# A change to a kernel

A Trainium2 kernel in raw Bass. Each change is traced through the code before it is run; then its result is given, and at the end why.

## The inputs

From the reference program:

~~~python
D_MODEL = 1024
BATCH = 1
SEQ = 256
DEPTH = 2
D_NSA = 512
D_LRU = 512
D_CONV = 512
D_MIX = D_NSA + D_LRU + D_CONV
HEAD_DIM = 64
N_HEADS = D_NSA // HEAD_DIM
N_KV = 2
N_REP = N_HEADS // N_KV
KV_W = N_KV * HEAD_DIM
L_CMP = 32
S_CMP = 16
CMP_HIDDEN = 256
L_SLC = 64
K_SEL = 16
WINDOW = 512
Q_BLOCK = 128
N_BRANCH = 3
ROPE_THETA = 10000.0
LRU_BLOCKS = 8
LRU_BLOCK_W = D_LRU // LRU_BLOCKS
LRU_CONV = 4
LRU_C = 8.0
CONV_K = 31
EPS = 1e-6
NEG = -1e30
FORCE = 1e4
COL_SIZES = (D_NSA, KV_W, KV_W, KV_W, KV_W, KV_W, KV_W, N_HEADS * N_BRANCH,
             D_NSA, D_LRU, D_LRU, D_CONV, D_CONV, D_CONV)
N_IN = D_NSA * 2 + KV_W * 6 + N_HEADS * N_BRANCH + D_LRU * 2 + D_CONV * 3
DEPTH_2 = 1
GRID_W = 64
CTX_LEN = 256
N_MOD = 6
MLA_HEADS = 4
MLA_Q_RANK = 256
MLA_KV_RANK = 128
MLA_NOPE = 128
MLA_ROPE = 64
MLA_V = 128
MLA_QK = MLA_NOPE + MLA_ROPE
ROPE_AXIS = MLA_ROPE // 2
ROPE_BASE = 10000.0
ML_HEADS = 4
ML_QK = 64
ML_V = 128
ML_CHUNK = 64
CONV_W = 3
PEER_HEADS = 8
def setup_inputs(seed=0):
    out = dict(first_inputs(seed))
    for name, value in second_inputs(seed + 1).items():
        if name != "x":
            out[name + "_2"] = value
    return out
def setup_inputs(seed=0):
    import zlib
    import numpy as np
    out = dict(_drawn_inputs(seed))
    spreads = {}
    factors = {'norm_g': 3.872,
     'b_gate': 8.0,
     'cmp_pos': 8.0,
     'lru_b_a': 8.0,
     'lru_b_i': 8.0,
     'conv_dw_b': 3.957,
     'conv_ln_g': 6.725,
     'conv_ln_b': 7.409,
     'final_g': 2.676,
     'b_ada_2': 5.685,
     'g_norm1_2': 8.0,
     'g_cq_2': 8.0,
     'g_ckv_2': 8.0,
     'g_qn_2': 8.0,
     'g_kn_2': 8.0,
     'b_igate_2': 64.0,
     'g_mlstm_2': 64.0,
     'g_norm2_2': 29.051}
    for name, (base, spread) in spreads.items():
        noise = np.random.default_rng([zlib.crc32(name.encode()), seed]).standard_normal(out[name].shape)
        drawn = base * np.exp(spread * noise) if base else spread * noise
        out[name] = __import__('jax').numpy.asarray(drawn.astype(out[name].dtype))
    for name, factor in factors.items():
        out[name] = (out[name] * factor).astype(out[name].dtype)
    return out
~~~

## The kernel

This version passes the check below. Parts that the changes do not touch are left out, as marked.

~~~python
from contextlib import ExitStack
import numpy as np
import concourse.bass as bass
from concourse import mybir
F32 = mybir.dt.float32
I32 = mybir.dt.int32
U32 = mybir.dt.uint32
ALU = mybir.AluOpType
ACT = mybir.ActivationFunctionType
AX = mybir.AxisListType
MUL, ADD, SUB, MAX, MIN = ALU.mult, ALU.add, ALU.subtract, ALU.max, ALU.min
P = 128
T = 256
NT = T // P
D = 1024
KT = D // P
DEPTH = 2
# ... lines 18 to 22 left out
FT = WIDE // P
# ... lines 24 to 29 left out
MLA_H, NOPE, ROPE2, MLA_V = 4, 128, 64, 128
# ... lines 31 to 39 left out
SIDE = 32
PEER_H, N_KEYS, TOPK = 8, 128, 16
SLOTS = PEER_H * TOPK
ROW_DW, ROW_LC, ROW_LCB, ROW_BA, ROW_BI, ROW_DWB, ROW_LNG, ROW_LNB, ROW_LAM, N_ROWS = (
# ... lines 44 to 49 left out
    parts = {}
# ... lines 51 to 60 left out
    half = ROPE2 // 4
# ... lines 62 to 68 left out
    at, where = 0, {}
# ... lines 70 to 115 left out
    def at(self, name, *key):
        return self.sem(name), self.counted[(name, *key)] if self.counted else 1
class Runs:
# ... lines 119 to 121 left out
    def wait_ge(self, sem, value):
        if self.met.get(sem.name, 0) < value:
            self.engine.wait_ge(sem, value)
            self.met[sem.name] = value
# ... lines 126 to 128 left out
    def mark(self, ins, tell=None):
# ... lines 130 to 132 left out
    def mm(self, out, lhsT, rhs, start=True, stop=True, tell=None, **kw):
        ins = self.engine.matmul(out, lhsT, rhs, start=start, stop=stop, **kw)
        if tell:
            self.mark(ins, tell)
    def turn(self, out, a, ident, tell=None):
# ... lines 138 to 141 left out
    def tt(self, out, a, b, op, tell=None, settled=True):
# ... lines 143 to 145 left out
    def ts(self, out, a, s1, op0, s2=None, op1=None, tell=None, settled=True):
        if settled:
            self.settle()
        if s2 is None:
            return self.mark(self.engine.tensor_scalar(out, a, s1, None, op0), tell)
        return self.mark(self.engine.tensor_scalar(out, a, s1, s2, op0, op1), tell)
    def stt(self, out, a, s, b, op0, op1, tell=None, settled=True):
# ... lines 153 to 155 left out
    def copy(self, out, a, tell=None, settled=True):
# ... lines 157 to 159 left out
    def inverse(self, out, a, tell=None):
        self.settle()
        return self.mark(self.engine.reciprocal(out, a), tell)
    def total(self, out, a, op, tell=None):
        self.settle()
        return self.mark(self.engine.tensor_reduce(out, a, AX.X, op), tell)
    def fill(self, out, value, tell=None):
        return self.mark(self.engine.memset(out, value), tell)
    def scan(self, out, a, b, init, op0, op1, tell=None, settled=True):
# ... lines 169 to 171 left out
    def with_total(self, out, a, b, scale, init, op0, op1, total, tell=None):
# ... lines 173 to 175 left out
    def f(self, out, a, func, tell=None, **kw):
        self.settle()
        return self.mark(self.engine.activation(out, a, func, **kw), tell)
    def copy(self, out, a, tell=None):
# ... lines 180 to 182 left out
    def tt(self, out, a, b, op, tell=None):
        self.settle()
        return self.mark(self.engine.tensor_tensor(out, a, b, op), tell)
    def copy(self, out, a, tell=None):
# ... lines 187 to 211 left out
    def tile(self, *key):
        return self.tiles[self.where(key)]
    def filled(self, *key):
        return (f"bank{self.where(key)}_filled", *key)
    def emptied(self, *key):
        return (f"bank{self.where(key)}_emptied", *key)
class Core:
    def __init__(self, nc, counted):
        self.nc = nc
        ev = self.events = Events(nc, counted)
        self.at = ev.at
# ... lines 223 to 226 left out
        self.sp = Sync(ev, nc.sync, "sp_done")
        tiles = [nc.alloc_psum_tensor(f"bank{i}", [P, 512], F32)[:] for i in range(8)]
        self.banks = Banks(ev, self.pe, tiles)
        self.held = tiles[4:]
    def full(self, *key):
        return self.at(*self.banks.filled(*key))
    def taken(self, *key):
        return self.at(*self.banks.emptied(*key))
# ... lines 235 to 240 left out
def condition_memory(nc, stack):
    def tile(name, shape, dt=F32):
        return stack.enter_context(nc.sbuf_tensor("cond_" + name, shape, dt))[:]
    return {name: tile(name, shape) for name, shape in (
        ("rows", [R_END, P]), ("vec", [P, R_END]), ("sT", [P, KT, SIDE]), ("mod", [P, 48, 2]), ("mod_rows", [P, 512]))}
def first_memory(nc, stack, cond):
    def tile(name, shape, dt=F32):
        return stack.enter_context(nc.sbuf_tensor(name, shape, dt))[:]
    m = {"weights": [tile(f"weights{i}", [P, 4096]) for i in range(4)], "cond": cond}
# ... lines 250 to 310 left out
    for half in range(2):
# ... lines 312 to 321 left out
    pe, at, take, filled = c.pe, c.at, c.banks.take, c.banks.filled
    ident, hT, mixT, cond = K["ident"], m["hT"], m["mixT"], m["cond"]
# ... lines 324 to 332 left out
    def by_token(name, tt, n=WIDE, l=l):
# ... lines 334 to 409 left out
        for half in range(2):
# ... lines 411 to 423 left out
        for half in range(2):
# ... lines 425 to 491 left out
    def mix_out(key, parts, tt, n):
        bank = take(key, l, tt, n)
        for i in parts:
            view, landed = weight(m, l, f"out{i}")
            pe.wait_ge(*at(*landed))
            for k in range(4):
                pe.mm(bank[:, :], mixT[:, 4 * i + k, tt * P:tt * P + P], view[:, k, n * 512:n * 512 + 512],
                      start=(i, k) == (parts[0], 0), stop=(i, k) == (parts[-1], 3),
                      tell=filled(key, l, tt, n) if (i, k) == (parts[-1], 3) else None)
# ... lines 501 to 553 left out
    for step in range(STEPS):
# ... lines 555 to 589 left out
    sp, this = c.sp, slice(l, l + 1)
# ... lines 591 to 611 left out
    sp, rows = c.sp, m["cond"]["rows"]
# ... lines 613 to 618 left out
    sp, rows, one = c.sp, m["rows"], slice(l, l + 1)
# ... lines 620 to 631 left out
    sp, at, one = c.sp, c.at, slice(l, l + 1)
# ... lines 633 to 649 left out
    sp, at = c.sp, c.at
# ... lines 651 to 686 left out
    dve.inverse(out, out, tell=tell)
def first_vector_start(c, m, K):
    dve, at = c.dve, c.at
# ... lines 690 to 693 left out
    dve, at = c.dve, c.at
# ... lines 695 to 703 left out
    for tt in range(NT):
# ... lines 705 to 708 left out
    for part in (part1, part2, part3):
# ... lines 710 to 719 left out
def h_filled(c, m, l, tt):
    dve = c.dve
    for half in range(2):
        dve.wait_ge(*c.full("xT", l, tt, half))
        for k in range(4):
            kt = 4 * half + k
            dve.ts(m["hT"][:, kt, tt * P:tt * P + P], c.banks.tile("xT", l, tt, half)[:, k * P:k * P + P],
                   m["gT"][:, kt:kt + 1], MUL, tell=c.banks.emptied("xT", l, tt, half) if k == 3 else None,
                   settled=False)
# ... lines 729 to 732 left out
def first_vector(c, m, K, x, l):
    dve, at, emptied = c.dve, c.at, c.banks.emptied
    tile, full = c.banks.tile, c.full
    hT, vec, mixT, cond = m["hT"], m["vec"], m["mixT"], m["cond"]
    fa, fb, fc, fd, conv, xc = m["fa"], m["fb"], m["fc"], m["fd"], m["conv"], m["xc"]
    ubuf, lbuf = m["ubuf"], m["lbuf"]
    def taps(out, src, row_w, row_b, first, end, tell=None):
        dve.settle()
        step = {}
        for j in range(first, end):
            for ch in range(FT):
                to = tell if (j, ch) == (end - 1, FT - 1) else None
# ... lines 745 to 753 left out
        taps(conv, ubuf, ROW_DW, ROW_DWB, first, end, tell=("conv_done", l) if end == DW_TAPS else None)
# ... lines 755 to 758 left out
    def rotate(tt, out, src, g, i, bank_tell=None, tell=None):
# ... lines 760 to 770 left out
        dve.tt(v2, a, s4, MUL, tell=bank_tell)
# ... lines 772 to 774 left out
    def queries(tt, l=l):
        dve.wait_ge(*full("q", l, tt))
        rotate(tt, qr[:, tt, :].rearrange("p (i g d) -> p g i d", g=KV, d=HD), one_head(tile("q", l, tt)[:, :]), KV, REP,
               emptied("q", l, tt), ("q_rotated", l, tt))
    def compressed_rotated(tt, l=l):
# ... lines 780 to 800 left out
    if l == 0:
        slots = [m["sc"][:, i * 2 * FT:(i + 1) * 2 * FT] for i in range(6)]
        lam, size = vec[:, :, ROW_LAM:ROW_LAM + DEPTH], slots[0].rearrange("p (c l) -> p c l", l=DEPTH)
# ... lines 804 to 823 left out
        dve.ts(sT, sT, 0.5, MUL, tell=("sT_ready", 0))
# ... lines 825 to 830 left out
    for tt in range(NT):
# ... lines 832 to 853 left out
    taps(xc, lbuf, ROW_LC, ROW_LCB, 0, LRU_TAPS, tell=("xc_ready", l))
# ... lines 855 to 874 left out
        dve.tt(pc, pc, wide(mc.unsqueeze(2), [P, HEADS, CMP_PAD]), SUB, tell=("c_shifted", l, u))
# ... lines 876 to 903 left out
        for part in range(2):
# ... lines 905 to 942 left out
        dve.tt(conv, conv, wide(mean.unsqueeze(1), [P, FT, T]), SUB, tell=("conv_centred", l))
# ... lines 944 to 946 left out
        dve.inverse(inv, inv, tell=("conv_inverse", l))
# ... lines 948 to 956 left out
        dve.stt(act, act, 1.0, conv, ADD, MUL, tell=("conv_act_ready", l))
# ... lines 958 to 961 left out
    def add_out(key, tt, n):
        dve.wait_ge(*full(key, l, tt, n))
        part = x[:, tt, n * 512:n * 512 + 512]
        dve.tt(part, tile(key, l, tt, n)[:, :], part, ADD, tell=emptied(key, l, tt, n), settled=False)
    def modulation(j):
        a = LAYER_ADA[l][j]
        dve.wait_ge(*full("mod", l, j))
        bias = wide(cond["vec"][:, R_ADA + 4 * a:R_ADA + 4 * a + 4].unsqueeze(2), [P, 4, 2])
        dve.tt(cond["mod"][:, 4 * a:4 * a + 4, :], tile("mod", l, j)[:, 0:8].rearrange("p (n a) -> p n a", a=2), bias, ADD,
               tell=emptied("mod", l, j))
# ... lines 972 to 1002 left out
        elif step in TAPS_AT and step != 3:
# ... lines 1004 to 1012 left out
    for step in range(STEPS):
# ... lines 1014 to 1038 left out
def first_scalar(c, m, x, l):
    act, at, emptied = c.act, c.at, c.banks.emptied
    tile, full = c.banks.tile, c.full
# ... lines 1042 to 1044 left out
    half, neg = (m["sc"][:, i * 2 * FT:(i + 1) * 2 * FT].rearrange("p (c l) -> p c l", l=DEPTH)[:, :, l] for i in range(2))
# ... lines 1046 to 1099 left out
    def lru_gates():
        act.wait_ge(*at("vec_halved", l))
        for i, (dst, row) in enumerate(((fa, ROW_BA), (fc, ROW_BI))):
            for ch in range(0, FT, 2):
                act.wait_ge(*full("lru_gate", l, i, ch))
                for e in range(2):
                    act.f(dst[:, ch + e, :], tile("lru_gate", l, i, ch)[:, e * T:e * T + T], ACT.Tanh, scale=0.5,
                          bias=vec[:, ch + e, row:row + 1], tell=emptied("lru_gate", l, i, ch) if e else None)
# ... lines 1108 to 1113 left out
        act.f(fd, fd, ACT.Sqrt, tell=("lru_root", l))
    def modulation(j):
        act.wait_ge(*full("ada", l, j))
        if j:
            act.wait_ge(*full("mod", l, j - 1))
        elif l:
            act.wait_ge(*full("mod", l - 1, 3))
# ... lines 1121 to 1158 left out
    for step in range(STEPS):
# ... lines 1160 to 1185 left out
SOURCES = [[(0, 1, 2), (0, 1, 2, 3)], [(0, 1, 2, 3), (0, 1, 3)]]
# ... lines 1187 to 1191 left out
def second_memory(nc, stack):
    def tile(name, shape, dt=F32):
        return stack.enter_context(nc.sbuf_tensor("e_" + name, shape, dt))[:]
# ... lines 1195 to 1205 left out
def mix_memory(nc, stack, second, cond):
    def tile(name, shape, dt=F32):
        return stack.enter_context(nc.sbuf_tensor("m_" + name, shape, dt))[:]
    m = dict(cond, gt2=second["gt2"])
    first, later = {}, {}
# ... lines 1211 to 1214 left out
        first[name] = tile(name + "0", shape)
    for name, shape in (("W", [P, 1, 2, TILES, P]), ("mixT", [P, KT, P]), ("o_gate", [P, ML_H * ML_V]),
                        ("qnT", [P, MLA_H, P]), ("hn", [P, ML_H, 2, ML_V + 1]), ("masked", [P, 1, 2, P])):
        later[name] = tile(name + "1", shape)
# ... lines 1219 to 1262 left out
def mix_tensor(c, m, K):
    pe, at, take, filled = c.pe, c.at, c.banks.take, c.banks.filled
# ... lines 1265 to 1327 left out
    def queries(i):
        view, landed = mix_weight(m, "uq")
        for half in range(2):
            bank = take("uq", i, half)
            pe.wait_ge(*at(*landed))
            for k in range(2):
                pe.mm(bank[:, 0:2 * QK], m["cqT"][:, k, i * P:i * P + P], view[:, k, half * 2 * QK:half * 2 * QK + 2 * QK],
                      start=k == 0, stop=k == 1, tell=filled("uq", i, half) if k else None)
    def keys_values(i):
        view, landed = mix_weight(m, "ukv")
        for half in range(2):
# ... lines 1339 to 1362 left out
    for n in range(len(HEAD_WORK) + 1):
        if n < len(HEAD_WORK):
            kind, i, _ = HEAD_WORK[n]
            if kind == "uq":
                queries(i)
# ... lines 1368 to 1371 left out
        for work in HEAD_FILL[n]:
            fill(*work)
# ... lines 1374 to 1382 left out
    for h in range(MLA_H):
        if h + 1 < MLA_H:
# ... lines 1385 to 1387 left out
        for work in TILE_FILL.get(h, ()):
            fill(*work)
        tile.att_turned(h)
# ... lines 1391 to 1400 stand in the diff
        self.c, self.m, self.K, self.tt, self.s = c, m, K, tt, m["tile"][tt]
        self.values, self.out = c.banks.tiles[(4, 6)[tt]], c.banks.tiles[6:8]
    def att_scores(self, h):
        c, m, tt = self.c, self.m, self.tt
        bank = c.banks.take("att_scores", tt, h)
        side, cols = slice((h % 2) * ROPE2, (h % 2) * ROPE2 + ROPE2), slice(tt * P, tt * P + P)
        c.pe.mm(bank[:, :], self.s["qnT"][:, h, :], m["knT"][:, h, :], start=True, stop=False)
        c.pe.mm(bank[:, :], m["qrT"][side, h // 2, cols], m["krT"][side, h // 2, :], start=False, stop=True,
                tell=c.banks.filled("att_scores", tt, h))
    def att_turned(self, h):
        c, tt, p_sb = self.c, self.tt, self.s["p_sb"]
# ... lines 1412 to 1416 left out
    def att_values(self, h):
        c, tt, PT = self.c, self.tt, self.s["PT"]
        c.pe.wait_ge(*c.taken("att_turned", tt, h))
        if h == 0 and tt:
            c.banks.leave(6)
        for ch in range(TILES):
            c.pe.mm(self.values[:, h * P:h * P + P], PT[:, h % PT.shape[1], ch * P:ch * P + P], self.m["vm"][:, ch, h, :],
                    start=ch == 0, stop=ch == TILES - 1, tell=("att_values", tt, h) if ch == TILES - 1 else None)
    def attention_turned(self):
        c, tt = self.c, self.tt
# ... lines 1427 to 1432 left out
        c, tt = self.c, self.tt
# ... lines 1434 to 1439 left out
        c, m, tt = self.c, self.m, self.tt
        half = slice((h % 2) * ML_QK, (h % 2) * ML_QK + ML_QK)
# ... lines 1442 to 1445 left out
    def outputs(self, h):
        c, tt, W = self.c, self.tt, self.s["W"]
        bank = c.banks.take("lstm_out", tt, h)
        c.pe.wait_ge(*c.taken("lstm_scores", tt, h))
        for d in range(2):
            srcs = SOURCES[tt][d]
            for src in srcs:
                c.pe.mm(bank[:, d * (ML_V + 1):(d + 1) * (ML_V + 1)], W[:, h % W.shape[1], d, src, :],
                        self.m["v_ext"][:, src, h, :], start=src == srcs[0], stop=src == srcs[-1],
                        tell=c.banks.filled("lstm_out", tt, h) if (d, src) == (1, srcs[-1]) else None)
    def lstm_turned(self, half):
        c, tt = self.c, self.tt
        bank = c.banks.take("lstmT", tt, half)
        c.pe.wait_ge(*c.at("lstm_gated", tt, half))
        for e in range(2):
            c.pe.turn(bank[:, e * P:e * P + P], self.s["hs"][:, 2 * half + e, :], self.K["ident"],
                      tell=c.banks.filled("lstmT", tt, half) if e else None)
    def mix_out(self, i, ks):
        c, m, tt = self.c, self.m, self.tt
        view, landed = mix_weight(m, f"out{i}" if (tt, i) != (1, 1) else "out1 again")
        c.pe.wait_ge(*c.at(*landed))
        if i == 0:
            c.pe.wait_ge(*c.taken("attT", tt))
            c.banks.leave(6)
# ... lines 1470 to 1480 stand in the diff
            bank = c.banks.take("h2T", tt, half)
            c.pe.wait_ge(*c.at("h2_normed", tt))
            for k in range(4):
                c.pe.turn(bank[:, k * P:k * P + P], self.s["xn"][:, (4 * half + k) * P:(4 * half + k + 1) * P], self.K["ident"],
                          tell=c.banks.filled("h2T", tt, half) if k == 3 else None)
def mix_load(c, m, A, name):
    sp = c.sp
# ... lines 1488 to 1506 left out
    sp, at = c.sp, c.at
# ... lines 1508 to 1522 left out
def mix_vector(c, m, K, x):
    dve, at, emptied = c.dve, c.at, c.banks.emptied
    tile, full = c.banks.tile, c.full
    hT, xn, ctx, mod, vec, small = m["hT"], m["xn"], m["ctx"], m["mod"], m["vec"], m["small"]
# ... lines 1527 to 1533 left out
    for tt in range(NT):
# ... lines 1535 to 1548 left out
        for tt in range(NT):
# ... lines 1550 to 1555 left out
    for name, a, to in (("ctxT", 1, m["hT_ctx"]), ("latT", 0, hT)):
# ... lines 1557 to 1596 left out
    def convolve(ch):
        src = qk_lat[:, ch, :] if ch < 4 else k_ctx[:, ch - 4, :]
        wc = ch if ch < 4 else ch - 2
        to = raw[:, ch % 2, :]
# ... lines 1601 to 1603 left out
    def silu(ch):
        dve.wait_ge(*at("raw_tanh", ch))
        to = T if ch < 4 else 0
# ... lines 1607 to 1622 left out
    def sums(d):
# ... lines 1624 to 1628 left out
        def end(ap, part):
            to = part * T + (T - 1 if d == 0 else 0)
# ... lines 1631 to 1638 left out
    dve.tt(E, F, M, ADD, tell=("E_sum", 0))
# ... lines 1640 to 1668 left out
        dve.tt(b, b, r1, ADD, tell=("heads_normed", n))
# ... lines 1670 to 1710 left out
class TileOnVector:
    def __init__(self, c, m, K, x, tt):
        self.c, self.m, self.K, self.x, self.tt, self.s = c, m, K, x, tt, m["tile"][tt]
        self.values, self.out = c.banks.tiles[(4, 6)[tt]], c.banks.tiles[6:8]
    def att_max(self, h):
        c, tt = self.c, self.tt
# ... lines 1717 to 1722 left out
    def attention_out(self):
        c, tt = self.c, self.tt
        den = self.m["att_den"][:, tt, :]
        c.dve.wait_ge(*c.taken("att_scores", tt, MLA_H - 1))
        c.dve.inverse(den, den)
        c.dve.wait_ge(*c.at("att_values", tt, MLA_H - 1))
        c.dve.tt(*(ap.rearrange("p (h d) -> p h d", h=MLA_H) for ap in (self.s["att"], self.values[:, :])),
                 wide(den.unsqueeze(2), [P, MLA_H, MLA_V]), MUL, tell=("att_ready", tt))
    def masked(self, h):
        c, tt, to = self.c, self.tt, self.s["masked"]
        c.dve.wait_ge(*c.full("levels", tt, h))
        if h >= to.shape[1]:
            c.dve.wait_ge(*c.taken("levels", tt, h - to.shape[1]))
        c.dve.stt(to[:, h % to.shape[1]], c.banks.tile("levels", tt, h)[:, 0:2 * P].rearrange("p (d t) -> p d t", d=2), -1.0,
                  self.K["masks"][:, ::-1], MUL, ADD, tell=("levels_masked", tt, h))
    def scored(self, h):
        c, tt, W = self.c, self.tt, self.s["W"]
        W = W[:, h % W.shape[1]]
# ... lines 1741 to 1748 left out
    def lstm_summed(self, half):
        c, m, tt, dve = self.c, self.m, self.tt, self.c.dve
# ... lines 1751 to 1760 left out
        dve.tt(b, num[:, :, 1, 0:ML_V], wide(d[:, :, 1:2], shape), MUL, settled=False)
# ... lines 1762 to 1765 left out
    def lstm_gated(self, half):
        c, m, tt, dve = self.c, self.m, self.tt, self.c.dve
        hs = slice(2 * half, 2 * half + 2)
        a, inv = self.s["hs"][:, hs], m["small"][:, 52 + 2 * half:54 + 2 * half]
        dve.wait_ge(*c.at("lstm_root", tt, half))
        dve.tt(a, a, wide(inv.unsqueeze(2), [P, 2, ML_V]), MUL)
# ... lines 1772 to 1786 stand in the diff
        c.dve.ts(self.s["xn"], self.x[:, tt, :], self.m["small"][:, 60 + tt:61 + tt], MUL, tell=("h2_normed", tt))
def mix_scalar(c, m, K, x):
    act, at, emptied = c.act, c.at, c.banks.emptied
    tile, full = c.banks.tile, c.full
    small, sq, ctx, vec = m["small"], m["sq"], m["ctx"], m["vec"]
    def squares(name, src):
        for tt in range(NT):
# ... lines 1794 to 1812 left out
        act.f(inv, root, ACT.Sqrt, tell=("m_root", name))
# ... lines 1814 to 1827 left out
    def product(n):
# ... lines 1829 to 1832 left out
        for half in range(2):
            to = slice(2 * half, 2 * half + 2)
# ... lines 1835 to 1858 left out
    for n in range(len(HEAD_WORK) + 1):
# ... lines 1860 to 1869 left out
        for name, o in HEAD_FILL[n]:
            if name == "v":
                values(o)
            elif name == "o":
                act.wait_ge(*full("o", o))
                act.f(m["tile"][o]["o_gate"], tile("o", o)[:, :], ACT.Tanh, scale=0.5, tell=emptied("o", o))
            elif name == "ada":
                modulation(o)
    t = TileOnScalar(c, m, K, x, 0)
# ... lines 1879 to 1891 stand in the diff
    t.lstm_root(1)
    t.lstm_turned(0)
    t.lstm_turned(1)
    t.squares()
    t.root()
class TileOnScalar:
    def __init__(self, c, m, K, x, tt):
        self.c, self.m, self.K, self.x, self.tt, self.s = c, m, K, x, tt, m["tile"][tt]
    def att_exp(self, h):
        c, m, tt, p_sb = self.c, self.m, self.tt, self.s["p_sb"]
        c.act.wait_ge(*c.at("att_max", tt, h))
        if h >= p_sb.shape[1]:
            c.act.wait_ge(*c.full("att_turned", tt, h - p_sb.shape[1]))
        c.act.f(p_sb[:, h % p_sb.shape[1], :], c.banks.tile("att_scores", tt, h)[:, :], ACT.Exp, scale=QK ** -0.5,
                bias=m["small"][:, 41 + 2 * (h % 2):42 + 2 * (h % 2)], accum_out=m["att_den"][:, tt, h:h + 1],
                tell=c.banks.emptied("att_scores", tt, h))
    def att_turned(self, h):
        c, tt, PT = self.c, self.tt, self.s["PT"]
        c.act.wait_ge(*c.full("att_turned", tt, h))
        if h >= PT.shape[1]:
            c.act.wait_ge(*c.at("att_values", tt, h - PT.shape[1]))
        c.act.copy(PT[:, h % PT.shape[1], :], c.banks.tile("att_turned", tt, h)[:, :], tell=c.banks.emptied("att_turned", tt, h))
    def attention_turned(self):
        c, tt = self.c, self.tt
# ... lines 1916 to 1918 left out
    def decays(self, h):
        c, m, tt, W = self.c, self.m, self.tt, self.s["W"]
        masked = self.s["masked"]
        c.act.wait_ge(*c.at("levels_masked", tt, h))
        c.act.wait_ge(*c.taken("lstm_cols"))
        if h >= W.shape[1]:
            c.act.wait_ge(*c.full("lstm_out", tt, h - W.shape[1]))
        work = sorted(((d, src) for d in range(2) for src in SOURCES[tt][d]), key=lambda w: w[1] != NT + tt)
        for d, src in work:
            bias, to = m["gcol"][:, d, src, h:h + 1], W[:, h % W.shape[1], d, src, :]
            if src == NT + tt:
                c.act.f(to, masked[:, h % masked.shape[1], d, :], ACT.Exp, bias=bias)
            else:
                c.act.f(to, c.banks.tile("levels", tt, h)[:, d * P:d * P + P], ACT.Exp, bias=bias, scale=-1.0,
                        tell=c.banks.emptied("levels", tt, h) if (d, src) == work[-1] else None)
    def outputs(self, h):
        c, tt = self.c, self.tt
# ... lines 1936 to 1942 left out
    def lstm_turned(self, half):
        c, tt = self.c, self.tt
        c.act.wait_ge(*c.full("lstmT", tt, half))
        for e in range(2):
            h = 2 * half + e
            c.act.f(self.s["mixT"][:, 4 + h, :], c.banks.tile("lstmT", tt, half)[:, e * P:e * P + P], ACT.Copy,
                    scale=self.m["g_ml"][:, h:h + 1], tell=c.banks.emptied("lstmT", tt, half) if e else None)
# ... lines 1950 to 1952 left out
        c.act.f(self.s["sq"], self.x[:, tt, :], ACT.Square, accum_out=self.m["small"][:, 56 + tt:57 + tt], tell=("m_squares", "h2", tt))
    def root(self):
# ... lines 1955 to 1969 stand in the diff
TURNS = [(h, 0) for h in range(LEAD)] + [(LEAD - 1, 1)] + [(h, t) for h in range(LEAD, PEER_H) for t in range(NT)]
TURNS += [(h, 1) for h in range(LEAD - 1)]
PER_TURN = BUFS // BATCH
BATCHES = len(TURNS) * PER_TURN
ROOM_AT = 16
PLACE = [g % 2 if g < ROOM_AT else (g - ROOM_AT + 2) % 4 for g in range(BATCHES)]
BEFORE = [max((f for f in range(g) if PLACE[f] == PLACE[g]), default=None) for g in range(BATCHES)]
# ... lines 1977 to 1992 stand in the diff
    work += [("att_turned", g - 1)] if 1 <= g <= MLA_H else []
    work += [("outputs", g - 5)] if 5 <= g < 5 + ML_H else []
    work += [("levels", g - 4)] if 4 <= g < 4 + ML_H else []
    return work + {5: [("att_out",)], 6: [("att_turn",)], 7: [("out0", 0)], 8: [("out0", 1), ("summed", 0)],
                   9: [("gated", 0), ("summed", 1)], 10: [("turn", 0), ("gated", 1)], 11: [("turn", 1), ("out1", 0)],
                   12: [("out1", 1), ("mixed",)], 13: [("normed",)], 14: [("filled",)], 15: [("quarter", 0)],
                   16: [("quarter", 1)], 17: [("quarter", 2)], 18: [("quarter", 3)]}.get(g, [])
def peer_memory(nc, stack, second, cond):
    def tile(name, shape, dt=F32):
        return stack.enter_context(nc.sbuf_tensor("e_" + name, shape, dt))[:]
    m = dict(second)
    m["uv"] = [tile(f"uv{j}", [P, 2 * D]) for j in range(BUFS)]
    more = tile("h2q1", [P, QUARTERS, D])
    left = second["hT"][:, KT * T:].rearrange("p (c d) -> p c d", c=2)
    m["h2q"] = [[left[:, 0], left[:, 1], second["h2q"][:, 0], second["h2q"][:, 1]], [more[:, c] for c in range(QUARTERS)]]
    m["hT"] = second["hT"][:, 0:KT * T].rearrange("p (k t) -> p k t", k=KT)
    m["scores"] = cond["mod_rows"][:, 0:2 * N_KEYS].rearrange("p (a k) -> p a k", a=2)
    return m
def peer_tensor(c, m, mix, K):
    pe, at, take, filled = c.pe, c.at, c.banks.take, c.banks.filled
    bank_k, bank_q = c.banks.tiles[0:2]
    acc = [c.banks.tiles[4:6], c.banks.tiles[6:8]]
    hT, ident = m["hT"], K["ident"]
# ... lines 2016 to 2025 left out
    def queries(k):
        tt = TURNS[k][1]
        if key_turn(k) == k:
            keys_turned(k)
            pe.wait_ge(*at("w_pq_in", k))
        if k:
# ... lines 2032 to 2037 stand in the diff
        pe.wait_ge(*at("keysT_set", key_turn(k)))
        pe.wait_ge(*at("qT_set", k))
        for a in range(2):
            pe.mm(bank_q[:, a * P:a * P + P], m["qT"][:, a, :], m["keysT"][:, a, :], tell=("scores_done", k) if a else None)
    def spread(bank, src, tell):
        bank = bank.rearrange("p (m c) -> p m c", c=QUARTERS)
        by_slot = src.rearrange("p (m s) -> p m s", s=QUARTERS)
        for q in range(QUARTERS):
            for s in range(QUARTERS):
                pe.mm(bank[SIDE * s:SIDE * s + SIDE, :, q], ident[:, q * SIDE:q * SIDE + SIDE], by_slot[:, :, s],
                      skip_group_check=True, tile_position=(0, SIDE * s), tell=tell if q == s == QUARTERS - 1 else None)
# ... lines 2049 to 2058 left out
    def quarter_turned(tt, q):
        tokens = slice(tt * P + q * SIDE, tt * P + q * SIDE + SIDE)
        for half in range(2):
            bank = take("h2q", tt, q, half)
            for k in range(4):
                for s in range(QUARTERS):
# ... lines 2065 to 2085 stand in the diff
        elif step == "halves":
            scores(k)
        elif step == "list":
            list_spread(k)
        elif step == "weights":
            weights_spread(k)
    first, later = TileOnTensor(c, mix, K, 0), TileOnTensor(c, mix, K, 1)
    def mixers(step, *a):
        if step == "att_scores":
            later.att_scores(*a)
        elif step == "att_turned":
            later.att_turned(*a)
        elif step == "levels":
            later.levels(*a)
            later.lstm_scores(*a)
        elif step == "outputs":
            later.outputs(*a)
        elif step == "att_turn":
            later.attention_turned()
        elif step == "out0":
            if a[0] == 0:
                c.banks.rotate(2, 3)
            later.mix_out(0, range(2 * a[0], 2 * a[0] + 2))
        elif step == "turn":
            later.lstm_turned(*a)
        elif step == "out1":
            later.mix_out(1, range(2 * a[0], 2 * a[0] + 2))
        elif step == "filled":
            later.normed_turned()
        elif step == "quarter":
            quarter_turned(1, *a)
# ... lines 2117 to 2124 stand in the diff
        quarter_turned(0, q)
    list_spread(0)
    weights_spread(0)
    queries(1)
# ... lines 2129 to 2145 stand in the diff
    sp, at = c.sp, c.at
    head = TURNS[k][0]
    if k:
        sp.wait_ge(*at("keys_turned", key_turn(k - 1)))
    sp.load(m["keys"], A["sub_keys_2"][:, head:head + 1].rearrange("o h a k d -> k (o h a) d"), "keys_in", k)
    if k:
        sp.wait_ge(*at("queries_done", k - 1))
    w_cols = A["w_pq_2"][:, :, head * 2 * P:(head + 1) * 2 * P]
    sp.load(m["w_pq"], w_cols.rearrange("o (k p) n -> p (o k) n", p=P), "w_pq_in", k)
def peer_sync(c, m, mix, A, x, out):
    sp, at = c.sp, c.at
# ... lines 2157 to 2163 stand in the diff
    for tt in range(NT):
        for h in range(2):
            cols = slice(h * 512, h * 512 + 512)
# ... lines 2167 to 2169 left out
def peer_vector(c, m, mix, K, x):
    dve, at = c.dve, c.at
    h2q, bank_k = m["h2q"], c.banks.tiles[0]
    acc = [c.banks.tiles[4:6], c.banks.tiles[6:8]]
    sv, si, sif, cand, hot, best, pos, part, partf, e01, gap, norm, rest = (
        m[n] for n in ("sv", "si", "sif", "cand", "hot", "best", "pos", "part", "partf", "e01", "gap", "norm", "rest"))
# ... lines 2176 to 2187 left out
    def halves(k):
# ... lines 2189 to 2193 left out
    def candidates(k):
# ... lines 2195 to 2201 left out
    def places(k):
        top, total = best[:, k % 2], norm[:, k % 2:k % 2 + 1]
        for a, (op, by) in enumerate(((ALU.logical_shift_right, 4), (ALU.bitwise_and, 15))):
            dve.ts(part, pos, by, op)
            dve.copy(partf, part)
# ... lines 2207 to 2216 left out
    def route(step, k):
        if step == "halves":
            halves(k)
        elif step == "candidates":
            candidates(k)
        elif step == "places":
            places(k)
        elif step == "list":
            listed(k)
    def dots(g, c0, c1):
        tt = TURNS[g // PER_TURN][1]
        for n in range(c0, c1):
# ... lines 2229 to 2235 stand in the diff
            dve.mark(c.nc.vector.tensor_tensor_reduce(u, u, h2q[tt][n], 1.0, 0.0, MUL, ADD, m["dot"][:, j:j + 1]),
                     ("dots_set", g, c0) if n == c1 - 1 else None)
    def diags(g, c0, c1):
        k, batch = divmod(g, PER_TURN)
# ... lines 2240 to 2258 stand in the diff
        elif step == "att_out":
            later.attention_out()
        elif step == "outputs":
            later.scored(*a)
        elif step == "summed":
            later.lstm_summed(*a)
        elif step == "gated":
            later.lstm_gated(*a)
        elif step == "normed":
            later.mean_inverse()
    def mixers_after(step, *a):
        if step == "levels":
            later.masked(*a)
        elif step == "mixed":
            later.mixed()
# ... lines 2274 to 2300 stand in the diff
def peer_scalar(c, m, mix, K, x):
    act, at = c.act, c.at
    bank_k, bank_q = c.banks.tiles[0:2]
# ... lines 2304 to 2308 left out
    def queries(k):
        if key_turn(k) == k:
            keys_turned(k)
        act.wait_ge(*at("queries_done", k))
        if k:
            act.wait_ge(*at("scores_done", k - 1))
        act.copy(m["qT"], bank_q[:, 0:2 * P].rearrange("p (a t) -> p a t", a=2), tell=("qT_set", k))
    def scores(k):
# ... lines 2317 to 2319 left out
        act.copy(m["scores"], bank_q[:, 0:2 * P].rearrange("p (a k) -> p a k", a=2), tell=("scores_set", k))
    def soft(k):
        act.wait_ge(*at("gap_set", k))
        act.f(m["best"][:, k % 2], m["gap"], ACT.Exp, accum_out=m["norm"][:, k % 2:k % 2 + 1], tell=("exp_set", k))
# ... lines 2324 to 2336 stand in the diff
            act.wait_ge(*c.full("h2q", tt, q, half))
            act.copy(m["h2q"][tt][q][:, half * 512:half * 512 + 512], c.banks.tile("h2q", tt, q, half),
                     tell=c.banks.emptied("h2q", tt, q, half))
    first, later = TileOnScalar(c, mix, K, x, 0), TileOnScalar(c, mix, K, x, 1)
    def mixers(step, *a):
        if step == "att_scores":
            later.att_exp(*a)
        elif step == "att_turned":
            later.att_turned(*a)
        elif step == "outputs":
            later.outputs(*a)
        elif step == "levels":
            later.decays(*a)
        elif step == "att_turn":
            later.attention_turned()
        elif step == "summed":
            later.lstm_root(*a)
        elif step == "turn":
            later.lstm_turned(*a)
        elif step == "mixed":
            later.squares()
# ... lines 2358 to 2367 stand in the diff
        quarter_set(0, q)
    soft(0)
    weighted(0)
    queries(1)
    scores(1)
    act.wait_ge(*at("spare_set", 0))
# ... lines 2374 to 2405 stand in the diff
                                                 in_offset=bass.IndirectOffsetOnAxis(ap=of, axis=0))
            c.events.tell(ins, f"uv_in{j}", g, by=16)
# ... lines 2408 to 2410 left out
def parts_of(nc, keep, A, out, counted):
    c = Core(nc, counted)
    _, where = constants()
    x = nc.alloc_sbuf_tensor("x_sb", [P, NT, D], F32)[:]
# ... lines 2415 to 2420 left out
    with ExitStack() as stack:
        first = first_memory(nc, stack, cond)
    with ExitStack() as stack:
        second = second_memory(nc, stack)
        with ExitStack() as inner:
            mix = mix_memory(nc, inner, second, cond)
# ... lines 2427 to 2481 left out
~~~

## The check

Each version is built for the chip and then run in the instruction-level simulator with its race detector on. The run must end, and the outputs must be finite and agree with the reference within bounds. A version can fail by a data race, a semaphore race, a deadlock, NaN or inf, wrong values, a read of memory that it has not written, or a refusal by the build. The simulator fills memory that was never written with NaN and refuses most reads of bytes that still belong to an earlier tile. The race detector takes semaphore waits and drains, with what follows from them, as order. Queue order serves between TensorE's matmuls and transposes, except in the row-tile case below; on another engine it does not order a compute instruction's write after an earlier compute instruction's read, whatever the distance. It also counts as data races, when nothing orders them, two engines on one PSUM bank and 32-partition quadrant, reads included; two matmuls from different row tiles of one tiling mode into one bank and quadrant; and two Pool instructions in which different Q7 cores both read or both write the same 16 partitions, the cores being counted from each operand's start partition. A wait on an engine's compute instruction covers its earlier compute instructions. Most reads of SBUF or PSUM bytes last written under another tensor's name are refused, padding included.

## Change 1, to the kernel above

~~~diff
--- before.py
+++ after.py
@@ -1391,10 +1391,11 @@
         tile.outputs(h)
         tile.att_values(h)
     tile.attention_turned()
+    tile.lstm_turned(0)
     tile.mix_out(0, range(4))
-    for half in range(2):
-        tile.lstm_turned(half)
-    tile.mix_out(1, range(4))
+    tile.lstm_turned(1)
+    tile.mix_out(1, range(2))
+    tile.mix_out(1, range(2, 4))
     c.banks.rotate(2, 3)
 class TileOnTensor:
     def __init__(self, c, m, K, tt):
@@ -1470,11 +1471,11 @@
             c.banks.leave(7)
         else:
             c.pe.wait_ge(*c.taken("lstmT", tt, ks[-1] // 2))
-        for k in ks:
-            for h in range(2):
+        for h in range(2):
+            for k in ks:
                 c.pe.mm(self.out[h][:, :], self.s["mixT"][:, 4 * i + k, :], view[:, k, h * 512:h * 512 + 512],
                         start=i + k == 0, stop=(i, k) == (1, 3), skip_group_check=True,
-                        tell=("mix_done", tt, i) if (k, h) == (3, 1) else None)
+                        tell=("mix_done", tt, i, h) if k == 3 else None)
     def normed_turned(self):
         c, tt = self.c, self.tt
         for half in range(2):
@@ -1772,15 +1773,22 @@
         dve.stt(a, self.s["o_gate"].rearrange("p (h v) -> p h v", h=ML_H)[:, hs], 1.0, a, ADD, MUL, tell=("lstm_gated", tt, half))
     def mixed(self):
         c, tt, xn = self.c, self.tt, self.s["xn"]
-        c.dve.wait_ge(*c.at("mix_done", tt, 1))
         for h in range(2):
             cols = slice(h * 512, h * 512 + 512)
+            c.dve.wait_ge(*c.at("mix_done", tt, 1, h))
             c.dve.tt(xn[:, cols], self.out[h][:, :], self.m["gt1"][:, cols], MUL)
             c.dve.tt(self.x[:, tt, cols], self.x[:, tt, cols], xn[:, cols], ADD, tell=("x_mixed", tt) if h else None)
     def mean_inverse(self):
         c, tt, small = self.c, self.tt, self.m["small"]
         c.dve.wait_ge(*c.at("m_squares", "h2", tt))
         mean_inverse(c.dve, small[:, 58 + tt:59 + tt], small[:, 56 + tt:57 + tt], D, ("m_inverse", "h2", tt))
+    def filled(self, to, half):
+        c, m, tt = self.c, self.m, self.tt
+        c.dve.wait_ge(*c.full("h2T", tt, half))
+        for k in range(4):
+            kt = 4 * half + k
+            c.dve.ts(to[:, kt, tt * P:tt * P + P], c.banks.tile("h2T", tt, half)[:, k * P:k * P + P], m["scale2"][:, kt:kt + 1], MUL,
+                     m["mod"][:, 24 + kt, 0:1], ADD, tell=c.banks.emptied("h2T", tt, half) if k == 3 else None, settled=False)
     def normed(self):
         c, tt = self.c, self.tt
         c.dve.wait_ge(*c.at("m_root", "h2", tt))
@@ -1879,13 +1887,13 @@
     t.decays(0)
     t.att_exp(0)
     for h in range(MLA_H):
+        if h + 1 < MLA_H:
+            t.decays(h + 1)
+            t.att_exp(h + 1)
         for name, o in TILE_FILL.get(h, ()):
             if name == "ada":
                 modulation(o)
         t.att_turned(h)
-        if h + 1 < MLA_H:
-            t.att_exp(h + 1)
-            t.decays(h + 1)
         t.outputs(h)
     t.lstm_root(0)
     t.attention_turned()
@@ -1955,15 +1963,14 @@
         c, tt, small = self.c, self.tt, self.m["small"]
         c.act.wait_ge(*c.at("m_inverse", "h2", tt))
         c.act.f(small[:, 60 + tt:61 + tt], small[:, 58 + tt:59 + tt], ACT.Sqrt, tell=("m_root", "h2", tt))
-    def filled(self, to):
+    def filled(self, to, half):
         c, m, tt = self.c, self.m, self.tt
-        for half in range(2):
-            c.act.wait_ge(*c.full("h2T", tt, half))
-            for k in range(4):
-                kt = 4 * half + k
-                c.act.f(to[:, kt, tt * P:tt * P + P], c.banks.tile("h2T", tt, half)[:, k * P:k * P + P], ACT.Identity,
-                        scale=m["scale2"][:, kt:kt + 1], bias=m["mod"][:, 24 + kt, 0:1],
-                        tell=(c.banks.emptied("h2T", tt, half) if k == 3 else None))
+        c.act.wait_ge(*c.full("h2T", tt, half))
+        for k in range(4):
+            kt = 4 * half + k
+            c.act.f(to[:, kt, tt * P:tt * P + P], c.banks.tile("h2T", tt, half)[:, k * P:k * P + P], ACT.Identity,
+                    scale=m["scale2"][:, kt:kt + 1], bias=m["mod"][:, 24 + kt, 0:1],
+                    tell=c.banks.emptied("h2T", tt, half) if k == 3 else None)
 BUFS, BATCH = TOPK, 4
 QUARTERS = P // SIDE
 LEAD = 6
@@ -1977,16 +1984,19 @@
 LAST_OF = {tile: max(k for k, t in enumerate(TURNS) if t[1] == tile) for tile in range(NT)}
 FIRST_OF = {tile: min(k for k, t in enumerate(TURNS) if t[1] == tile) for tile in range(NT)}
 def parts_of_batch(g):
-    return [(c, c + 1) for c in range(BATCH)] if g == BATCHES - 1 else [(0, BATCH)]
+    size = 1 if g == BATCHES - 1 else 2 if g < ROOM_AT else BATCH
+    return [(c, c + size) for c in range(0, BATCH, size)]
+def last_part(g):
+    return g, parts_of_batch(g)[-1][0]
 def routing_at(g):
-    steps = {0: [("halves", 1)], 1: [("candidates", 1), ("places", 1), ("queries", 2)], 2: [("list", 1), ("halves", 2)],
-             3: [("weights", 1)]}
-    work = list(steps.get(g, ()))
-    for k in range(2, len(TURNS)):
+    early = {0: [("halves", 1)], 1: [("candidates", 1), ("places", 1)], 2: [("list", 1), ("queries", 2)],
+             3: [("weights", 1), ("halves", 2)], 4: [("candidates", 2)], 5: [("places", 2)], 6: [("list", 2)], 7: [("weights", 2)]}
+    work = list(early.get(g, ()))
+    for k in range(3, len(TURNS)):
         for step, at_batch in (("queries", 4 * k - 7), ("halves", 4 * k - 6), ("candidates", 4 * k - 5), ("places", 4 * k - 4),
                                ("list", 4 * k - 3), ("weights", 4 * k - 2)):
-            if at_batch == g and (step, k) not in (("queries", 2), ("halves", 2)):
-                work.insert(0, (step, k))
+            if at_batch == g:
+                work.append((step, k))
     return work
 def second_tile_at(g):
     work = [("att_scores", g)] if g < MLA_H else []
@@ -2032,6 +2042,8 @@
             pe.wait_ge(*at("scores_set", k - 1))
         for a in range(2):
             for kt in range(KT):
+                if k in (FIRST_OF[0], FIRST_OF[1]) and kt % 4 == 0:
+                    pe.wait_ge(*c.taken("h2T", tt, kt // 4))
                 pe.mm(bank_q[:, a * P:a * P + P], m["w_pq"][:, kt, a * P:a * P + P], hT[:, kt, tt * P:tt * P + P],
                       start=kt == 0, stop=kt == KT - 1, tell=("queries_done", k) if (a, kt) == (1, KT - 1) else None)
     def scores(k):
@@ -2065,21 +2077,20 @@
                     pe.mm(bank[s * SIDE:s * SIDE + SIDE, k * P:k * P + P], hT[:, 4 * half + k, tokens], ident,
                           skip_group_check=True, tile_position=(0, s * SIDE),
                           tell=filled("h2q", tt, q, half) if (k, s) == (3, QUARTERS - 1) else None)
-    def add(g):
+    def add(g, c0, c1):
         k, batch = divmod(g, PER_TURN)
         tt = TURNS[k][1]
         first, last = (k, batch) == (FIRST_OF[tt], 0), (k, batch) == (LAST_OF[tt], PER_TURN - 1)
         if first:
             for bank in ((4, 5), (6, 7))[tt]:
                 c.banks.leave(bank)
-        for c0, c1 in parts_of_batch(g):
-            pe.wait_ge(*at("diags_set", g, c0))
-            for h in range(2):
-                for n in range(c0, c1):
-                    j = PLACE[g] * BATCH + n
-                    pe.mm(acc[tt][h][n * SIDE:n * SIDE + SIDE, :], m["diag"][:, j, :], m["uv"][j][:, D + h * 512:D + h * 512 + 512],
-                          start=first, stop=last, skip_group_check=True, tile_position=(0, n * SIDE),
-                          tell=(f"uv_free{PLACE[g]}", g) if h and n == BATCH - 1 else None)
+        pe.wait_ge(*at("diags_set", g, c0))
+        for h in range(2):
+            for n in range(c0, c1):
+                j = PLACE[g] * BATCH + n
+                pe.mm(acc[tt][h][n * SIDE:n * SIDE + SIDE, :], m["diag"][:, j, :], m["uv"][j][:, D + h * 512:D + h * 512 + 512],
+                      start=first, stop=last, skip_group_check=True, tile_position=(0, n * SIDE),
+                      tell=(f"uv_free{PLACE[g]}{n // 2}", g) if h and n % 2 else None)
     def route(step, k):
         if step == "queries":
             queries(k)
@@ -2117,8 +2128,6 @@
     c.banks.leave(0)
     c.banks.leave(1)
     first.normed_turned()
-    for half in range(2):
-        pe.wait_ge(*c.taken("h2T", 0, half))
     queries(0)
     scores(0)
     for q in range(QUARTERS):
@@ -2129,17 +2138,19 @@
     scores(1)
     c.banks.rotate(2, 3, 7)
     for g in range(BATCHES):
-        for step in routing_at(g):
-            if step != ("halves", 1):
+        work = routing_at(g)
+        for step in work:
+            if step[0] != "queries" and step != ("halves", 1):
                 route(*step)
         for step in second_tile_at(g):
             mixers(*step)
-        if g == 14:
-            for half in range(2):
-                pe.wait_ge(*c.taken("h2T", 1, half))
-        add(g)
-        if 1 <= g <= MLA_H:
-            later.att_values(g - 1)
+        for part in parts_of_batch(g):
+            add(g, *part)
+            if part[0] == 0 and 1 <= g <= MLA_H:
+                later.att_values(g - 1)
+        for step in work:
+            if step[0] == "queries":
+                route(*step)
 def key_turn(k):
     return k - 1 if k and TURNS[k][0] == TURNS[k - 1][0] else k
 def load_head(c, m, A, k):
@@ -2157,7 +2168,7 @@
     sp.wait_ge(*c.full("rope", len(HEAD_WORK) - 1))
     for k in range(len(TURNS)):
         if k == 5:
-            sp.wait_ge(*at("mix_done", 1, 0))
+            sp.wait_ge(*at("mix_done", 1, 0, 1))
             mix_load(c, mix, A, "out1 again")
         if key_turn(k) == k:
             load_head(c, m, A, k)
@@ -2229,7 +2240,7 @@
             j = PLACE[g] * BATCH + n
             dve.wait_ge(*at(f"uv_in{j}", g))
             if n == c0 and BEFORE[g] is not None:
-                dve.wait_ge(*at("gelu_set", BEFORE[g], 0))
+                dve.wait_ge(*at("gelu_set", *last_part(BEFORE[g])))
             if g // PER_TURN == FIRST_OF[tt] and n == c0:
                 dve.wait_ge(*c.taken("h2q", tt, QUARTERS - 1, 1))
             u = m["uv"][j][:, 0:D]
@@ -2240,19 +2251,21 @@
         j0, j1 = PLACE[g] * BATCH + c0, PLACE[g] * BATCH + c1
         dve.wait_ge(*at("gelu_set", g, c0))
         if BEFORE[g] is not None:
-            dve.wait_ge(*at(f"uv_free{PLACE[g]}", BEFORE[g]))
+            for half in range(c0 // 2, (c1 + 1) // 2):
+                dve.wait_ge(*at(f"uv_free{PLACE[g]}{half}", BEFORE[g]))
         dve.wait_ge(*at("weight_set", k))
         dve.tt(m["w"][:, j0:j1], m["act"][:, j0:j1], m["weight"][:, k % 2, batch * BATCH + c0:batch * BATCH + c1], MUL)
         shape = [P, j1 - j0, SIDE]
         dve.tt(m["diag"][:, j0:j1], wide(K["fold"].unsqueeze(1), shape), wide(m["w"][:, j0:j1].unsqueeze(2), shape), MUL,
                tell=("diags_set", g, c0))
     def finish(tt):
-        dve.wait_ge(*at(f"uv_free{PLACE[LAST_OF[tt] * PER_TURN + PER_TURN - 1]}", LAST_OF[tt] * PER_TURN + PER_TURN - 1))
+        g = LAST_OF[tt] * PER_TURN + PER_TURN - 1
+        dve.wait_ge(*at(f"uv_free{PLACE[g]}1", g))
         for h in range(2):
             cols = slice(h * 512, h * 512 + 512)
             dve.tt(h2q[tt][0][:, cols], acc[tt][h], m["gt2"][:, cols], MUL)
             dve.tt(x[:, tt, cols], x[:, tt, cols], h2q[tt][0][:, cols], ADD, tell=("x_final", tt, h))
-    later = TileOnVector(c, mix, K, x, 1)
+    first, later = TileOnVector(c, mix, K, x, 0), TileOnVector(c, mix, K, x, 1)
     def mixers(step, *a):
         if step == "att_scores":
             later.att_max(*a)
@@ -2274,27 +2287,26 @@
         elif step == "normed":
             later.normed()
     dve.fill(m["spare"], 0.0, tell=("spare_set", 0))
+    first.filled(m["hT"], 1)
     for step in ("halves", "candidates", "places", "list"):
         route(step, 0)
     for g in range(BATCHES):
-        if g == BATCHES - 1:
-            for part in parts_of_batch(g):
-                dots(g, *part)
-                diags(g, *part)
-            break
-        dots(g, 0, BATCH)
+        parts = parts_of_batch(g)
+        dots(g, *parts[0])
         for step in second_tile_at(g):
-            if step[0] != "scored":
-                mixers(*step)
+            mixers(*step)
         if g >= ROOM_AT:
             for step in routing_at(g):
                 route(*step)
-        diags(g, 0, BATCH)
+        diags(g, *parts[0])
         for step in second_tile_at(g):
             mixers_after(*step)
         if g < ROOM_AT:
             for step in routing_at(g):
                 route(*step)
+        for more in parts[1:]:
+            dots(g, *more)
+            diags(g, *more)
         if g == (LAST_OF[0] + 1) * PER_TURN:
             finish(0)
     finish(1)
@@ -2324,13 +2336,13 @@
     def weighted(k):
         act.wait_ge(*at("weight_spread", k))
         if k >= 2:
-            act.wait_ge(*at("diags_set", (k - 2) * PER_TURN + PER_TURN - 1, 0))
+            act.wait_ge(*at("diags_set", *last_part((k - 2) * PER_TURN + PER_TURN - 1)))
         act.copy(m["weight"][:, k % 2], bank_k[:, 2 * P:2 * P + BUFS], tell=("weight_set", k))
     def gelu(g, c0, c1):
         cols = slice(PLACE[g] * BATCH + c0, PLACE[g] * BATCH + c1)
         act.wait_ge(*at("dots_set", g, c0))
         if BEFORE[g] is not None:
-            act.wait_ge(*at("diags_set", BEFORE[g], 0))
+            act.wait_ge(*at("diags_set", *last_part(BEFORE[g])))
         act.f(m["act"][:, cols], m["dot"][:, cols], ACT.Gelu, tell=("gelu_set", g, c0))
     def quarter_set(tt, q):
         for half in range(2):
@@ -2358,10 +2370,11 @@
         elif step == "normed":
             later.root()
         elif step == "filled":
-            later.filled(m["hT"])
+            later.filled(m["hT"], 0)
+            later.filled(m["hT"], 1)
         elif step == "quarter":
             quarter_set(1, *a)
-    first.filled(m["hT"])
+    first.filled(m["hT"], 0)
     queries(0)
     scores(0)
     for q in range(QUARTERS):
@@ -2374,32 +2387,34 @@
     for g in range(BATCHES):
         work = routing_at(g)
         for step, k in work:
-            if step == "queries":
-                queries(k)
-            elif step == "weights":
+            if step == "weights":
                 weighted(k)
             elif step == "halves" and k > 1:
                 scores(k)
         for part in parts_of_batch(g):
             gelu(g, *part)
-        for step in second_tile_at(g):
-            mixers(*step)
+            if part[0] == 0:
+                for step in second_tile_at(g):
+                    mixers(*step)
+                soft_at = [k for step, k in work if step == "candidates"]
+                for k in soft_at:
+                    soft(k)
+                if soft_at or second_tile_at(g):
+                    act.f(m["spare"], m["spare"], ACT.Gelu)
         for step, k in work:
-            if step == "candidates":
-                soft(k)
-        if g < ROOM_AT + 4:
-            act.f(m["spare"], m["spare"], ACT.Gelu)
+            if step == "queries":
+                queries(k)
 def peer_gpsimd(c, m, A):
     pool, at = c.pool, c.at
     for g in range(BATCHES):
         k, batch = divmod(g, PER_TURN)
         if batch == 0:
             pool.wait_ge(*at("list_set", k))
-        if BEFORE[g] is not None:
-            pool.wait_ge(*at(f"uv_free{PLACE[g]}", BEFORE[g]))
-        elif g >= ROOM_AT:
+        if BEFORE[g] is None and g >= ROOM_AT:
             pool.wait_ge(*c.taken("h2T", 1, 1))
         for n in range(BATCH):
+            if BEFORE[g] is not None:
+                pool.wait_ge(*at(f"uv_free{PLACE[g]}{n // 2}", BEFORE[g]))
             j = PLACE[g] * BATCH + n
             of = m["listed"][:, k % 2, batch * BATCH + n:batch * BATCH + n + 1]
             ins = c.nc.gpsimd.indirect_dma_start(out=m["uv"][j], out_offset=None, in_=A["experts"],
~~~

### Trace

1. Inventory, in diff order.
- PE tile 0 tail: `lstm_turned(0)` goes before `mix_out(0, ...)`, and `mix_out(1)` splits in two.
- `mix_out`: h outer, k inner; `mix_done` keyed by h.
- DVE `mixed` waits per h; new DVE `filled(to, half)`; ACT `filled` takes a half.
- ACT tile 0 loop: `decays(h+1)`, `att_exp(h+1)` move before `att_turned(h)`.
- `parts_of_batch`: size 2 for g<16, 4 for 16..62, 1 for 63. `last_part` is new. `routing_at` is re-timed and appends.
- PE `queries` waits on h2T per kt group; `add(g,c0,c1)`; semaphores `uv_free{place}{half}`; queries run last in a batch; the g==14 wait goes.
- SP waits `mix_done(1,0,1)`.
- DVE and ACT loops run part 0, side work, remaining parts; Pool waits per n.

2. `mix_out`. Tile 0, i=0, ks 0..3: bank 6 gets k=0..3 and tells (0,0,0); bank 7 then tells (0,0,1). Start falls at k=0 in each bank. For tile 1, ks (0,1) then (2,3) tell only at k==3, once per h. `mixed` reads bank 6 after `mix_done(tt,1,0)` while PE writes bank 7, a different bank. SP's (1,0,1) is the last matmul of i=0. Every key awaited is produced.

3. Tile 0 `lstm_turned(0)` now precedes `leave(6)`. Could this cycle? It needs `lstm_gated(0,0)`, which needs ACT `lstm_root(0)`, issued before ACT `attention_turned`. PE has already issued attT. The bodies of `take` and `leave` are left out, but a bank held by lstmT is emptied by ACT `lstm_turned(0)`, which needs nothing from `mix_out`. `mix_out(1, range(2))` waits lstmT half 0 and the second call half 1, matching mixT entries 4,5 and 6,7.

4. ACT tile 0 loop. At h=0 it wants levels(1) and att_scores(1), which PE's `if h + 1 < MLA_H` block issues before `att_turned(0)`. `decays(h+1)` waits `lstm_out(h+1-W.shape[1])`. Tile 0's W shape is left out. With two slots that is outputs(h-1), already issued; with one it is outputs(h), which needs decays(h) and, since att_turned(h) stands before it on PE, exp(h), both earlier on ACT. The order inside the DVE loop and the fills is not printed; no printed line closes a cycle.

5. DVE `first.filled(m["hT"], 1)`. Operands are a PSUM tile, two [P,1] fp32 scalars in SBUF and an SBUF output, legal for VectorE. `settled=False`: the wait on `full("h2T",0,1)` follows PE's wait on DVE's `h2_normed`, so DVE's earlier writes of scalars are covered if DVE made them; `mod` is written by DVE's `modulation(j)`, the writer of `scale2` lies in left-out lines, but ACT read the same data before. ACT has the other bank and kt 0..3, DVE kt 4..7. PE waits `taken("h2T", tt, kt // 4)` at kt 0 and 4 for k=0, before quarter_turned(0).

6. The g==14 wait is gone; `quarter_turned(1,0)` at g=15 reads hT for tile 1 before queries(6) at g=17. Does anything order it? `c.banks.rotate(2, 3)` at out0 leaves two banks; h2T halves use one each, and the next two takes, h2q (1,0,0) and (1,0,1), reuse them in the same order. A take that waits for the bank's `emptied` orders half 0's read after ACT's half 0 writes, and half 1 likewise. Closed by `bank = take("h2q", tt, q, half)`, subject to that body.

7. `uv_free`. `if h and n % 2`: n=1 tells half 0, n=3 half 1, for sizes 1, 2 and 4. The h=0 matmuls of those n come earlier on TensorE. `diags` range: (0,2)→{0}; (2,4)→{1}; (0,4)→{0,1}; (1,2)→{0}; (3,4)→{1}. Pool g=16, 17 (places 2, 3) have no BEFORE and wait `taken("h2T",1,1)`; g=18 has BEFORE 14, and both halves were told. `finish` waits half 1, told at n=3, h=1, the last matmul.

8. `leave` is called twice for g=0 (two parts). In the earlier version `mix_out` with i=0 ran twice for tile 1 and called `leave(6)` twice, so repetition is tolerated. `start=first` in both parts clears only quadrant n, so parts do not clear each other.

9. `last_part`: g=3 gives (3,2), told by diags(3,2,4); g=20 gives (20,0). `weighted(2)` at g=7 waits (3,2). `gelu(2,0,2)` waits diags_set(0,2), emitted in DVE's batch 0.

10. Batch cycle, g=1. DVE: dots(1,0), att_max(1), diags(1,0) (needs gelu(1,0)), candidates(1), then places(1) needing exp. ACT: gelu(1,0), exp(1), att_turned(0), soft(1), then gelu(1,2). PE: att_scores(1), att_turned(0), add part 0, att_values(0), add part 2. No engine waits on a later item. At g=12 ACT squares waits x_mixed, which DVE issues after diags(12,0), before dots(12,2). At g=19 ACT's soft(6) follows gelu(19), and DVE's candidates(6) precedes diags(19).

11. Routing pairs. queries(2) ends g=2, halves(2) opens g=3; in general 4k-7 end, 4k-6 start, and ACT matches. Places 5, list 6, weights 7, used at batch 8. Candidates(3) shares g=7 with weights(2); the old table had candidates(2) and weights(1) together at g=3, so hidden waits already met that pairing.

12. bank_k (bank 0). If keys_turned writes it, at the end of g=2 it follows list_spread(1), read by DVE's listed(1). PE has waited `diags_set(2,2)`, issued by DVE after routing(2), so listed(1) is finished. For g≥16 routing precedes `diags_set(g,0)`; also covered. The other direction: weights_spread(k-1) now comes, except at k=3, before scores(k) and its `keysT_set` wait, perhaps while ACT still copies keysT. The waits of list_spread, weights_spread and keys_turned are left out. The old order already ran list_spread(k-1) directly after queries(k) with no printed keysT wait, so some unseen line must cover that; whether it also covers weights_spread, or waits for a key now turned later, cannot be read.

13. Forecast. No printed line gives a failure. The riskiest new access is the bank_k write of weights_spread ahead of `keysT_set`, and next the hT read at g=15, closed by the bank take. Keys, halves and parts all pair up, so a pass is the likelier result; a race or a cycle around bank_k is the main remaining risk.

Verdict before the run: it passes the check (chance of passing: 66 in 100).

### Result

The version passed the check. It also gave the right result on a Trainium2 chip.

## Why change 1 passed

A near version deadlocked:

~~~text
DeadlockException: Deadlock detected!
simulate(): machine quiescent with 40 timeline(s) still parked — deadlock:
  Core 0: DVE waits for ACT, ACT waits for DVE.
  Core 0: DVE is stuck at I-7472 (EventSemaphore, just before kernel.py:162): keys_by_act (Sem156) is 8 and must be >= 9. ACT I-9664 (Activation, kernel.py:178) would add 1, but comes 4 instructions after I-9660, where ACT is stuck; 68 more instructions would add to 
~~~

From that version to this one:

~~~diff
--- before.py
+++ after.py
@@ -2041,12 +2041,10 @@
         if k:
             pe.wait_ge(*at("scores_set", k - 1))
-        for half in range(2):
-            if k in (FIRST_OF[0], FIRST_OF[1]):
-                pe.wait_ge(*c.taken("h2T", tt, half))
-            for a in range(2):
-                for kt in range(4 * half, 4 * half + 4):
-                    pe.mm(bank_q[:, a * P:a * P + P], m["w_pq"][:, kt, a * P:a * P + P], hT[:, kt, tt * P:tt * P + P],
-                          start=kt == 0, stop=kt == KT - 1, skip_group_check=True,
-                          tell=("queries_done", k) if (a, kt) == (1, KT - 1) else None)
+        for a in range(2):
+            for kt in range(KT):
+                if k in (FIRST_OF[0], FIRST_OF[1]) and kt % 4 == 0:
+                    pe.wait_ge(*c.taken("h2T", tt, kt // 4))
+                pe.mm(bank_q[:, a * P:a * P + P], m["w_pq"][:, kt, a * P:a * P + P], hT[:, kt, tt * P:tt * P + P],
+                      start=kt == 0, stop=kt == KT - 1, tell=("queries_done", k) if (a, kt) == (1, KT - 1) else None)
     def scores(k):
         pe.wait_ge(*at("keysT_set", key_turn(k)))
@@ -2399,11 +2397,11 @@
                 for step in second_tile_at(g):
                     mixers(*step)
-                if second_tile_at(g):
+                soft_at = [k for step, k in work if step == "candidates"]
+                for k in soft_at:
+                    soft(k)
+                if soft_at or second_tile_at(g):
                     act.f(m["spare"], m["spare"], ACT.Gelu)
         for step, k in work:
-            if step == "candidates":
-                soft(k)
-                act.f(m["spare"], m["spare"], ACT.Gelu)
-            elif step == "queries":
+            if step == "queries":
                 queries(k)
 def peer_gpsimd(c, m, A):
~~~

The tightest spot is batch 1, where `early` puts `candidates` and `places` of turn 1 together while the batch has two parts. DVE runs both steps before the `for more in parts[1:]` loop, so it needs turn 1's exponential before it issues `dots` for columns 2 and 3. ACT supplies it because `soft(k)` stands under `if part[0] == 0`, ahead of the second `gelu`.

The near version called `soft(k)` only after all parts. ACT's second `gelu` then waited for `dots_set` of part 2, which DVE issues after `places(1)`, and DVE waited for the exponential. The message shows this cycle: DVE parked just before the reciprocal (in `inverse`), needing an Activation 4 instructions past ACT's stop. It names neither the turn nor the batch, so batch 1 is likely, read from the code.

The other hunk closes a fault the deadlock hid. Both `a` halves share `bank_q`. Interleaved, the `start` of a=1 clears the whole bank's bits in those quadrants, so a=0 at kt=4 overwrites its partial sum, by the Trainium skill's PSUM page. With `a` outermost, a=0 finishes before a=1 starts.

The trace in hindsight. Step 10 decided it: it walks batch 1 and places soft(1) before gelu(1,2), exactly the order the near version lacked. Step 12's open doubt, bank_k and `keysT_set`, rested on left-out lines; the run settles that no race or cycle was reported there. Steps 3, 4 and 6 also leaned on unseen bodies of `take`, `leave` and the fills, and the run reported no fault there. The trace did not examine the accumulation order in `queries`; the passing version is sound there.

To carry over. When a batch is split into parts and side work is placed between them, check that no engine puts a value's producer after the later parts while its consumer stands before them. When waits are moved inside accumulation loops, check that one group ends before another starts in the same bank and quadrants.
